# A change to a kernel

A Trainium2 kernel in raw Bass. Each change is traced through the code before it is run; then its result is given, and at the end why.

## The inputs

From the reference program:

~~~python
D_MODEL = 1024
BATCH = 1
SEQ = 256
DEPTH = 1
CHUNK = 64
Q_BLOCK = 128
A_HEADS = 8
A_HEAD_DIM = D_MODEL // 16
A_WIDTH = A_HEADS * A_HEAD_DIM
POOL_WINDOWS = (2, 4, 8, 16)
POOL_GROUPS = len(POOL_WINDOWS)
POOL_WIDTH = D_MODEL // 4
POOL_GROUP_DIM = POOL_WIDTH // POOL_GROUPS
CONV_WIDTH = D_MODEL // 4
CONV_K = 3
N_BRANCH = 3
MIX_WIDTH = A_WIDTH + POOL_WIDTH + CONV_WIDTH
D_FF = 4 * D_MODEL
RMS_EPS = 1e-6
NEG_INF = -1e30
IN_COLS = 3 * A_WIDTH + A_HEADS + POOL_WIDTH + 3 * CONV_WIDTH + N_BRANCH * D_MODEL
MIX_WIDTH_2 = D_MODEL
HEAD_DIM = 64
A_WIDTH_2 = D_MODEL // 4
B_WIDTH = D_MODEL // 2
C_WIDTH = D_MODEL // 4
A_HEADS_2 = A_WIDTH_2 // HEAD_DIM
B_HEADS = B_WIDTH // HEAD_DIM
C_GROUPS = C_WIDTH // HEAD_DIM
IN_COLS_2 = 2 * A_WIDTH_2 + 3 * B_WIDTH + 2 * C_WIDTH
CHUNK_2 = 128
MOBA_BLOCK = 256
MOBA_TOPK = 3
Q_BLK = 64
CONV_WIDTH_2 = 31
MEM_LEN = 256
X_HEADS = 4
X_HEAD_DIM = D_MODEL // X_HEADS
D_FF_2 = 4 * D_MODEL
EPS = 1e-6
def setup_inputs(seed=0):
    out = dict(first_inputs(seed))
    for name, value in second_inputs(seed + 1).items():
        if name != "x":
            out[name + "_2"] = value
    return out
def setup_inputs(seed=0):
    import zlib
    import numpy as np
    out = dict(_drawn_inputs(seed))
    spreads = {}
    factors = {'g_mix_post': 2.904,
     'g_ff_pre': 2.889,
     'g_ff_post': 3.222,
     'b_f': 64.0,
     'pool_scale': 2.904,
     'gate_ln_g_2': 14.076,
     'gate_ln_b_2': 35.165,
     'b_s_2': 25.903,
     'b_dw_2': 3.026,
     'conv_gn_b_2': 20.365,
     'conv_gn_g_2': 4.137,
     'post_ffn_g_2': 2.732}
    for name, (base, spread) in spreads.items():
        noise = np.random.default_rng([zlib.crc32(name.encode()), seed]).standard_normal(out[name].shape)
        drawn = base * np.exp(spread * noise) if base else spread * noise
        out[name] = __import__('jax').numpy.asarray(drawn.astype(out[name].dtype))
    for name, factor in factors.items():
        out[name] = (out[name] * factor).astype(out[name].dtype)
    return out
~~~

## The kernel

This version passes the check below. Parts that the changes do not touch are left out, as marked.

~~~python
from contextlib import ExitStack
import numpy as np
import concourse.bass as bass
import concourse.mybir as mybir
from concourse.alu_op_type import AluOpType as ALU
F32 = mybir.dt.float32
F32R = mybir.dt.float32r
ACT = mybir.ActivationFunctionType
AX = mybir.AxisListType
P = 128
D = 1024
S = 256
NT = S // P
KD = D // P
UK = 2
UN = 512
RING = 4
NEG = -1e30
EPS = 1e-6
NH, DH = 8, 64
XD = 256
WINDOWS = (2, 4, 8, 16)
TAPS3, TAPS31 = 3, 31
FF_STEPS = 8
# ... lines 25 to 30 stand in the diff
           ("conv_gn_g_2", 2), ("conv_gn_b_2", 2), ("gate_ln_g_2", 2), ("gate_ln_b_2", 2))
COL_AT = dict(zip([n for n, _ in COLUMNS], np.cumsum([0] + [k for _, k in COLUMNS]).tolist()))
N_COLS = sum(k for _, k in COLUMNS)
G_MEM, G_MIX, B_ADA, G_FF, G_MIX2, G_X2, G_FF2 = (COL_AT[n] for n in (
    "mem_g_2", "g_mix_pre", "b_ada", "g_ff_pre", "pre_mix_g_2", "pre_x_g_2", "pre_ffn_g_2"))
# ... lines 36 to 51 left out
ADA_FIRST, ADA_LATE, ADA_UNITS, ADA_RING, ADA_UNIT = 16, 40, 48, 6, 20
# ... lines 53 to 87 left out
    for c0 in (2048, 512, 1024):
# ... lines 89 to 97 left out
def ada_source(t, a):
    w = t["w_ada"][0]
    if a < ADA_FIRST:
        rows = w[bass.ds((a % RING) * UK * P, UK * P)]
# ... lines 102 to 114 left out
    def at(self, n):
        return self.sem, self.base + n
# ... lines 117 to 154 left out
        self.taken = shared.stage("hidden_taken", 2 * FF_STEPS - 2)
# ... lines 156 to 164 left out
class Signals:
    def __init__(self, new):
# ... lines 167 to 169 left out
        self.ada_used = new("ada_used")
        self.act_own, self.dve_own, self.pool_own = new("act_own"), new("dve_own"), new("pool_own")
        self.mem_in = new("mem_in")
# ... lines 173 to 179 stand in the diff
        self.ident_ok, self.upper_ok, self.mask_ok, self.dist_ok, self.consts_ok, self.wsT_ok, self.pad_zero = (
            new("ident_ok"), new("upper_f32_ok"), new("mask_ok"), new("dist_ok"), new("consts_ok"), new("wsT_ok"),
# ... lines 182 to 200 left out
        self.q_out, self.k_out = new("q_out"), new("k_out")
# ... lines 202 to 208 stand in the diff
        self.mixers_ps, self.mixers_hi, self.mixers_br = new("mixers_ps"), new("mixers_hi"), new("mixers_br")
        self.gates_out = new("gates_out")
        self.ff_shift_ps, self.ff_shift = new("ff_shift_ps"), new("ff_shift")
        self.merged_two = new("merged_two")
# ... lines 213 to 219 stand in the diff
        self.gate_var, self.gate_rstd, self.v_normed = new("gate_var"), new("gate_rstd"), new("gate_v_normed")
# ... lines 221 to 232 left out
class Memory:
    def __init__(self, nc, ctx):
        def sb(name, shape, dt=F32):
            return ctx.enter_context(nc.sbuf_tensor(name, [P] + shape, dt))
# ... lines 237 to 239 left out
        with nc.sbuf_tensor("ada_ring", [P, 2, UK, UN], F32) as ada_raw, nc.sbuf_tensor("ada_acc", [P, 4, UN], F32) as acc:
# ... lines 241 to 244 left out
        with nc.sbuf_tensor("h_f32", [P, KD, S], F32) as h_f32:
# ... lines 246 to 251 left out
        with nc.sbuf_tensor("mem_k", [P, KD, S], F32) as mem_k:
# ... lines 253 to 257 left out
        self.ada_late = self.qT[:, :, :].rearrange("p a s -> p (a s)")
        self.kT = sb("k_T", [4, S])
        self.v_tok = sb("v_tok", [NT, NH * DH])
        mix = self.mix = sb("mix", [KD, S])
# ... lines 262 to 268 stand in the diff
        self.mask = sb("mask", [S])
        self.dist = sb("neg_dist", [S])
        self.blockmean = sb("block_mean", [P])
        self.cols = sb("vector_columns", [N_COLS])
        self.half = sb("minus_half", [KD])
        self.adacol = sb("ada_cols", [32])
# ... lines 275 to 291 left out
        self.banks = ctx.enter_context(nc.psum_tensor("bank", [P, 8, UN], F32))
        self.bank = [self.banks[:, b, :] for b in range(8)]
# ... lines 294 to 324 left out
    def slot(self, u):
# ... lines 326 to 348 left out
    def then(self, ins):
        self.mark(ins)
        self.wait()
def parts():
    return [(e, tt, c0, c1) for e in range(2) for tt, (c0, c1) in enumerate(CUTS)]
def sp_program(nc, t, out, m, s):
# ... lines 355 to 361 left out
    def load_ada(a):
        slot = ada_slot(a)
# ... lines 364 to 367 left out
        dst = m.ada_raw[slot]
        for i, src in enumerate(ada_source(t, a)):
# ... lines 370 to 399 left out
def act_program(nc, t, m, s):
    act = nc.scalar
    own = Own(act, s.act_own)
    bank, cols, stat, mix, gates = m.bank, m.cols, m.stat, m.mix, m.gates
# ... lines 404 to 412 left out
    def square_sum(turn, tt, src, junk=m.junk):
# ... lines 414 to 419 left out
    def gain_hi(turn, gain, dst, pairs=range(KD // 2), ps=m.chunk_ps, single=None):
# ... lines 421 to 433 left out
        for dst, done in ((m.h_hi, turn.hi), (m.h_f32, turn.made)):
# ... lines 435 to 447 left out
    def load_row(dst, name, sem, c0=0):
        act.dma_start(dst, t[name][0:1, c0:c0 + D].broadcast_to([P, D])).then_inc(sem, DMA)
# ... lines 450 to 461 left out
        for e, tt, c0, c1 in parts():
# ... lines 463 to 469 left out
        for e, tt, c0, c1 in parts():
# ... lines 471 to 479 left out
    act.dma_start(cols[:, :], t["columns"]).then_inc(s.cols_in, DMA)
    act.wait_ge(s.cols_in, DMA)
    act.activation(m.silu_c[:, :], cols[:, 0:KD], ACT.Silu).then_inc(s.silu_ok, 1)
    for tt in range(NT):
        act.wait_ge(s.x_in[tt], DMA)
# ... lines 485 to 516 left out
    after(14)
    act.wait_ge(s.fl_neg, 1)
# ... lines 519 to 526 stand in the diff
            if step == at + 1:
                exponentials(s.att1, g, m.soft1[g])
# ... lines 529 to 539 left out
    for c in range(6):
        for j in range(RING):
# ... lines 542 to 559 left out
            if i == 13:
                act.wait_ge(s.mixers_ps, 1)
                act.wait_ge(s.conv_ok, 1)
                act.activation(m.br_hi[:, 4, :], bank[7][:, 0:S], ACT.Copy, scale=cols[:, C_POOL:C_POOL + 1])
                act.activation(m.br_hi[:, 5, :], bank[7][:, S:2 * S], ACT.Copy,
# ... lines 565 to 574 stand in the diff
            act.copy(two(m.h_hi, 4 * n + 2 * i), m.merged_ps(n, i)).then_inc(s.merged_hi, 1)
    for j in range(2 * RING):
        after(BRANCH + j)
        if j < NT:
            if j == 0:
                act.wait_ge(s.mem_in, DMA)
# ... lines 581 to 598 left out
    act.wait_ge(s.ff_cols, 2)
# ... lines 600 to 612 left out
    def feed_forward(f, post, beside=None):
# ... lines 614 to 647 left out
        for i in range(FF_STEPS - 1):
            last = i == FF_STEPS - 2
# ... lines 650 to 693 left out
    for u0, dst, sem, b0 in ((Q2, m.qT, s.q2_out, 2), (K2, m.kT, s.k2_out, 0)):
# ... lines 695 to 705 left out
        if step in (1, 2, 8, 9):
            g = (1, 2, 8, 9).index(step)
            exponentials(a, g, m.soft2[g])
        if step in (2, 3):
            normalize(a, step - 2, m.soft2[step - 2])
        if step in (4, 5, 13):
# ... lines 712 to 722 left out
        if step in (13, 15):
# ... lines 724 to 828 left out
    def tile_gain(tt, b):
        act.wait_ge(s.tile_turned, 2 * tt + b + 1)
        for k in range(4 * b, 4 * b + 4):
            act.activation(m.h_hi[:, k, tt * P:tt * P + P], m.tile_ps(tt, k), ACT.Copy,
                           scale=cols[:, G_FF2 + k:G_FF2 + k + 1]).then_inc(s.tile_hi, 1)
# ... lines 834 to 840 left out
def dve_program(nc, m, s):
    dve = nc.vector
    own = Own(dve, s.dve_own)
    bank, cols, stat, mix, gates = m.bank, m.cols, m.stat, m.mix, m.gates
# ... lines 845 to 851 left out
    def ada():
# ... lines 853 to 859 left out
        acc = m.ada_acc[:, at:at + n, :].rearrange("p a n -> p (a n)") if a < ADA_LATE else m.ada_late
        slot, loads = ada_slot(a), ada_loads(a)
        w = m.ada_raw[slot][:, k, :] if n == 1 else m.ada_raw[slot].rearrange("p k n -> p (k n)")
        if k == 0:
            dve.wait_ge(s.ada_in[slot], loads * DMA)
        if kc == 0:
# ... lines 866 to 872 stand in the diff
                dve.wait_ge(s.ada_used, a)
            else:
                own.wait()
            ins = dve.scalar_tensor_tensor(out=acc, in0=w, scalar=m.silu_c[:, kc:kc + 1], in1=acc, op0=ALU.mult,
                                           op1=ALU.add)
        if k == 0 and n == 1 and a != ADA_DIRECT[0]:
            own.mark(ins)
        else:
            ins.then_inc(s.ada_used, 1)
# ... lines 882 to 893 left out
    def gain_lo(turn, gain, dst_hi, dst_lo, pairs=range(KD // 2), ps=m.chunk_ps, single=None):
# ... lines 895 to 900 left out
    def shifted(turn, gain, shift, k):
        if k % 2 == 0:
            dve.wait_ge(*turn.hi.at(k + 2))
        dve.tensor_scalar(m.h_f32[:, k, :], m.chunk_ps(k), gain[:, k:k + 1], shift[:, k:k + 1], ALU.mult,
                          ALU.add).then_inc(turn.made.sem, 1)
# ... lines 906 to 912 left out
    def take_half(u_end, b, dst, sem):
        dve.wait_ge(s.used, u_end)
        dve.tensor_copy(dst, bank[b][:, :]).then_inc(sem, 1)
    def take_lo(hi_done, b0, hi, dst, sem, n=0):
        for i in range(2):
            dve.wait_ge(hi_done, n + i + 1)
            dve.tensor_tensor(pair(dst, 2 * i), bank[b0 + i][:, :], as_f32(pair(hi, 2 * i)), ALU.subtract).then_inc(sem, 1)
# ... lines 920 to 942 stand in the diff
        if factor is None:
            ins = dve.tensor_tensor(m.norm[:, tt, cs], bank[b][:, :], row[:, cs], ALU.mult)
        else:
            ins = dve.scalar_tensor_tensor(out=m.norm[:, tt, cs], in0=bank[b][:, :], scalar=factor[:, tt:tt + 1],
                                           in1=row[:, cs], op0=ALU.mult, op1=ALU.mult)
        ins.then_inc(post.scaled.sem, 1)
    def post_add(post, tt, width):
        dve.wait_ge(*post.scaled.at(post.nth(1, tt)))
        dve.wait_ge(*post.rstd.at(tt + 1))
        for n in range(D // width):
            cs = slice(n * width, n * width + width)
            dve.scalar_tensor_tensor(out=m.x[:, tt, cs], in0=m.norm[:, tt, cs], scalar=stat[:, 28 + tt:29 + tt],
                                     in1=m.x[:, tt, cs], op0=ALU.mult, op1=ALU.add).then_inc(post.x.sem, 1)
    def take_scores(a, g, b0, b1, soft, forget):
        dve.wait_ge(*a.scores.at(g + 1))
        mx, negmx, _ = m.pair_stats(g)
        for e, tt, c0, c1 in parts():
            src = bank[b1 if e else b0][:, c0:c1]
# ... lines 961 to 971 left out
        for e, tt, c0, c1 in parts():
# ... lines 973 to 985 left out
    def split_to_branch(src, tile, n, done):
        ks = slice(tile, tile + n)
        own.then(dve.tensor_copy(m.br_hi[:, ks, :], src))
        dve.tensor_tensor(m.br_lo[:, ks, :], src, as_f32(m.br_hi[:, ks, :]), ALU.subtract).then_inc(done, 1)
# ... lines 990 to 1062 left out
        ins = dve.tensor_tensor(m.fl[:, tt, :], bank[4][:, tt * NH:tt * NH + NH], m.bf_row[:, :], ALU.add)
# ... lines 1064 to 1077 left out
    def attention1(step):
        if step == 1:
            rows = slice(0, 2 * NH)
            dve.wait_ge(s.cum_ps, 1)
            dve.wait_ge(s.consts_ok, 1)
# ... lines 1083 to 1085 left out
            dve.scalar_tensor_tensor(out=m.key_sums[rows, :], in0=as_f32(m.key_round[rows, :]),
                                     scalar=m.low_rows[rows, :], in1=bank[7][rows, 0:S], op0=ALU.mult,
                                     op1=ALU.add).then_inc(s.key_sums, 1)
            dve.wait_ge(s.cum_out, 1)
            dve.wait_ge(s.mask_ok, 1)
        for g, at in enumerate(ATT1_AT):
# ... lines 1092 to 1096 left out
        for g, at in enumerate(ATT1_AT):
# ... lines 1098 to 1104 left out
    for c in range(6):
        for j in range(RING):
            i = RING * c + j
# ... lines 1108 to 1117 stand in the diff
                    ins = dve.scalar_tensor_tensor(out=m.br_lo[:, 4 + tile, :], in0=bank[7][:, tile * S:tile * S + S],
                                                   scalar=cols[:, C_POOL + tile:C_POOL + tile + 1],
# ... lines 1120 to 1130 left out
    for n in range(2):
        for br, (units, banks) in enumerate(zip(((0, 1), (2,), (3,)), BRANCH_BANKS[n])):
            for j in units:
                u = BRANCH + RING * n + j
                if j == units[-1]:
# ... lines 1136 to 1141 left out
                    for i in range(2 if br else 0):
# ... lines 1143 to 1145 left out
                        acc = pair(m.h_f32, 4 * n + 2 * i)
                        dve.tensor_tensor(acc, acc, pair(gates, KD * br + 4 * n + 2 * i),
                                          ALU.add).then_inc(s.merged_sum if br == 2 else s.merged_two, 1)
                after(u)
                if n and j == 1:
                    merged_lo(0)
    for j in range(RING):
# ... lines 1153 to 1164 stand in the diff
    after(OUT + RING)
    after(OUT + RING + 1)
    scale_rows(s.ff1t, 0, m.x)
    post_scale(s.post1, 1, 1, OUT_BANKS[1][1], m.rows[:, 0, :])
    post_add(s.post1, 1, D)
# ... lines 1170 to 1172 left out
    dve.wait_ge(s.ff_cols, 2)
# ... lines 1174 to 1183 left out
    dve.wait_ge(s.small_in, SMALL_LOADS * DMA)
    for tile in range(2):
        row = m.bs_row[:, tile, :]
        ins = dve.scalar_tensor_tensor(out=row, in0=bank[3][:, tile * P:tile * P + P],
# ... lines 1188 to 1195 stand in the diff
                for i in range(2):
                    dve.wait_ge(*f.out.at(2 * j + i + 1))
                    h = m.hid[:, 2 * i:2 * i + 2, :]
                    dve.tensor_tensor(h, h, m.banks[:, banks[i]:banks[i] + 2, 0:S],
                                      ALU.add).then_inc(f.taken.sem, 1)
            for i in range(2):
                dve.wait_ge(*(f.taken.at(2 * j + i - 1) if j else f.out.at(i + 1)))
# ... lines 1203 to 1230 left out
        for i in range(FF_STEPS - 1):
            last = i == FF_STEPS - 2
# ... lines 1233 to 1239 left out
            for q in range(RING):
                after(u + RING + q)
                if beside:
                    beside(i, q)
            if not last:
                hidden_lo(i + 1, 0)
            u += 2 * RING
        if post.order is BY_HALF:
            for q in range(RING):
                if q % 2:
                    n = q // 2
                    for tt in range(NT):
                        post_scale(post, n, tt, 4 + 2 * n + tt, row)
# ... lines 1253 to 1279 left out
    def conv_taps(n):
        for _ in range(n):
            k, tile = taps[0] // 2, taps[0] % 2
            taps[0] += 1
            done = (s.taps0, s.taps1)[tile]
# ... lines 1285 to 1289 left out
            else:
                dve.wait_ge(done, k)
                ins = dve.scalar_tensor_tensor(out=m.conv_y2[:, tile, :], in0=m.pad_u[:, tile, k:k + S], scalar=w,
                                               in1=m.conv_y2[:, tile, :], op0=ALU.mult, op1=ALU.add)
            ins.then_inc(done, 1)
# ... lines 1295 to 1329 left out
        if step in (0, 1, 6, 7):
            g = (0, 1, 6, 7).index(step)
            take_scores(a, g, pair_bank(g), pair_bank(g) + 1, m.soft2[g], False)
        if step in (2, 3, 9, 10):
# ... lines 1334 to 1341 left out
        if step in (13, 15):
# ... lines 1343 to 1423 left out
        if step in (6, 7):
# ... lines 1425 to 1460 left out
def pool_program(nc, t, m, s):
    pool = nc.gpsimd
    own = Own(pool, s.pool_own)
    stat, mix, gates, cols = m.stat, m.mix, m.gates, m.cols
# ... lines 1465 to 1472 left out
        ins = rstd(stat[:, tt:tt + 1], stat[:, 2 + tt:3 + tt], stat[:, 4 + tt:5 + tt], D)
# ... lines 1474 to 1478 left out
    def norm_both(turn):
        pool.wait_ge(*turn.squares.at(NT))
        rstd(stat[:, 0:2], stat[:, 2:4], m.r_token, D).then_inc(turn.rstd.sem, 1)
# ... lines 1482 to 1486 left out
    def post_rstd(post, tt, c=1.0 / D):
        pool.wait_ge(*post.squares.at(post.nth(1, tt)))
        dst = stat[:, 28 + tt:29 + tt]
        own.then(pool.tensor_scalar(stat[:, 26 + tt:27 + tt], stat[:, 21 + 2 * tt:22 + 2 * tt], c,
                                    stat[:, 24 + tt:25 + tt], ALU.mult, ALU.add))
        ins = pool.tensor_tensor(dst, stat[:, 26 + tt:27 + tt], m.half[:, 0:1], ALU.pow)
# ... lines 1493 to 1500 left out
    then_sem(pool.affine_select(out=m.ident[:, :], in_=m.ident[:, :], compare_op=ALU.not_equal, fill=1.0, base=0,
                                pattern=[[-1, P]], channel_multiplier=1), s.ident_ok, 1)
    own.then(pool.memset(m.half[:, :], -0.5))
    then_sem(pool.memset(m.ones[:, :], 1.0), s.ones_ok, 1)
    norm_rows(s.xm)
    def load_small(dst, src):
        pool.dma_start(dst, src).then_inc(s.small_in, DMA)
# ... lines 1508 to 1515 left out
    then_sem(pool.affine_select(out=m.dist[:, :], in_=m.dist[:, :], compare_op=ALU.is_ge, fill=NEG, base=P,
# ... lines 1517 to 1522 stand in the diff
    own.then(pool.memset(m.blockmean[0:64, 0:64], 1.0 / 64))
# ... lines 1524 to 1531 left out
    then_sem(pool.memset(m.pad_u[:, :, :], 0.0), s.consts_ok, 1)
    pool.wait_ge(s.used, 3 * RING - 1)
    fl_at = 3 * NH * DH
    pool.dma_start(m.w_fl[:, :, :], t["w_in"][0][:, fl_at:fl_at + NH].rearrange("(k p) n -> p k n",
                                                                                p=P)).then_inc(s.fl_in, DMA)
    pool.dma_start(m.bf_row[:, :], t["b_f"][0:1, :].broadcast_to([P, NH])).then_inc(s.fl_in, DMA)
# ... lines 1538 to 1540 left out
    for g in range(4):
        c = 64 * (g % 2)
        pool.dma_start(m.wpool[c:c + 64, g // 2, c:c + 64], t["w_pool"][0][g]).then_inc(s.wpool_in, DMA)
    pool.wait_ge(s.small_in, SMALL_LOADS * DMA)
# ... lines 1545 to 1549 left out
    for tile in range(2):
# ... lines 1551 to 1553 left out
        src = m.pad_u[:, tile, 0:padw + S]
        bufs = (m.win_a, m.win_b)
        for step in range(2 * tile + 2):
            shift = 2 ** step
            rows = slice(64, P) if step == 2 * tile + 1 else slice(0, P)
            dst = bufs[step % 2]
# ... lines 1560 to 1563 left out
            src = dst
        for rows, buf in ((slice(0, 64), low), (slice(64, P), src)):
# ... lines 1566 to 1608 left out
def pe_program(nc, m, s):
    pe = nc.tensor
    bank, mix = m.bank, m.mix
    free = {}
    def claim(*banks):
        for b in banks:
            if b in free:
                pe.wait_ge(*free.pop(b))
# ... lines 1617 to 1622 left out
        slot = m.slot(u)
# ... lines 1624 to 1638 left out
    def lead_tokens(u, k0, x_hi, x_lo, outs, first, last, turn, claims):
        pe.wait_ge(s.hi_done, u + 1)
        slot = m.slot(u)
        for k in range(UK):
# ... lines 1643 to 1650 left out
            for tt in reversed(range(NT)):
                tok = slice(tt * P, tt * P + P)
                pe.matmul(outs[tt], x_hi[:, k0 + k, tok], m.lo[:, slot, k, :], start=False, stop=False,
                          skip_group_check=True)
# ... lines 1655 to 1661 left out
    def split_features(u, j, x_hi, x_lo, b0, beside=None):
        pe.wait_ge(s.hi_done, u + 1)
        slot = m.slot(u)
# ... lines 1665 to 1676 left out
    def unit_features(u, k0, x_hi, x_lo, banks, first, last, tiles=4, beside=None):
        pe.wait_ge(s.lo_done, u + 1)
        slot = m.slot(u)
# ... lines 1680 to 1688 left out
    def unit_both(u, k0, x_both, tops, first, last):
        pe.wait_ge(s.lo_done, u + 1)
        slot = m.slot(u)
# ... lines 1692 to 1699 left out
    def unit_tokens(u, k0, x_hi, x_lo, outs, first, last, cols=slice(0, UN), start_first=True, beside=None,
                    tiles=range(NT)):
        pe.wait_ge(s.lo_done, u + 1)
        slot = m.slot(u)
# ... lines 1704 to 1721 left out
    def features(u, j, x_hi, x_lo, b0, beside=None):
        unit_features(u, UK * j, x_hi, x_lo, (b0, b0 + 1), j == 0, j == RING - 1, beside=beside).then_inc(s.used, 1)
    def leading(u, j, x_hi, x_lo, b0, turn):
        lead_features(u, UK * j, x_hi, x_lo, (b0, b0 + 1), j == 0, j == RING - 1, turn).then_inc(s.used, 1)
    def tokens(u, k0, x_hi, x_lo, b0, first, last, beside=None):
        unit_tokens(u, k0, x_hi, x_lo, (bank[b0][:, :], bank[b0 + 1][:, :]), (first,) * NT,
                    (last,) * NT, beside=beside).then_inc(s.used, 1)
# ... lines 1729 to 1731 left out
    def transposes(turn, src, tt, chunks, ps=m.chunk_ps):
# ... lines 1733 to 1745 left out
    def turn_x(turn, post):
        claim(4, 5, 6, 7)
        for tt in range(NT):
# ... lines 1749 to 1768 stand in the diff
        for j in range(RING):
            if n == 0:
                features(u + j, j, m.memT_hi, m.memT_lo, b0, beside=beside if j == RING - 1 else None)
            else:
                tokens(u + j, UK * j, m.memT_hi, m.memT_lo, b0, j == 0, j == RING - 1)
            if j == RING - 1:
                done, c = (s.mem_keys, 1) if n == 0 else (s.mem_values, 2 * n - 4)
# ... lines 1776 to 1783 left out
    pe.wait_ge(s.x_in[0], DMA)
# ... lines 1785 to 1791 left out
    def norm_columns(q, b):
        claim(b)
        pe.wait_ge(s.ada_used, RING * q + RING)
        ada_columns(q, 1, b).then_inc(s.mix_cols_ps, 1)
        free[b] = s.mix_cols, 2 * q + 1
    def next_columns(q):
        def beside(i):
# ... lines 1799 to 1801 left out
    def forget_logits(i):
        if i == 0:
            claim(4)
            pe.wait_ge(s.fl_in, 2 * DMA)
# ... lines 1806 to 1812 left out
    def cumulative():
# ... lines 1814 to 1821 left out
        rows = slice(0, 2 * NH)
# ... lines 1823 to 1825 left out
        free[6], free[7] = (s.cum_out, 1), (s.key_sums, 1)
    def first_sums(b, chunk, w, rhs, first, last):
        for i in range(2):
            c = (2 * i + chunk) * P
            mm = pe.matmul(bank[b][:, i * P:i * P + P], w[:, c:c + P], rhs, start=first and i == 0, stop=last,
                           skip_group_check=True)
# ... lines 1832 to 1840 left out
    for b, chunk, done in ((6, 0, s.first_cols_ps), (0, 1, s.mix_cols_ps)):
        first_sums(b, chunk, m.ada_acc[:, 0, :], m.ones[:, :], False, True).then_inc(done, 1)
    free[0], free[6] = (s.mix_cols, 1), (s.first_cols, 1)
    run_up(1)
    for q in range(RING):
        for j, i in enumerate(FIRST_SLABS):
# ... lines 1847 to 1854 left out
            else:
                beside = None
                if j == RING - 1:
                    beside = next_columns(q + 1) if q < RING - 1 else forget_logits
# ... lines 1859 to 1861 left out
    free[5] = s.v_sum, 4
    free[2] = free[3] = s.k_out, 2
    free[6] = free[7] = s.mixA_out, 2
    def scores(a, g, banks, forget=False):
        for e, tt, c0, c1 in parts():
            rows = slice(64 * e, 64 * e + 64)
# ... lines 1868 to 1873 left out
        free[banks[0]] = free[banks[1]] = a.logits.at(g + 1)
    def add_sums(a, g, banks, i):
        e, tt, c0, c1 = parts()[i]
        head = 2 * g + e
        mm = pe.matmul(bank[banks[e]][:, c0:c1], m.pick[:, head:head + 1].to_broadcast([P, P]),
                       m.key_sums[:, 0:c1 - c0], start=False, stop=True, skip_group_check=True)
# ... lines 1880 to 1888 left out
        free[banks[0]] = free[banks[1]] = a.probT.at(g + 1)
# ... lines 1890 to 1900 left out
        free[b] = a.br.at(g + 1)
    def beside1(step):
        here = ATT1_AT.index(step) if step in ATT1_AT else None
        turn = ATT1_AT.index(step - 5) if step - 5 in ATT1_AT else None
        turned = ATT1_AT.index(step - 6) if step - 6 in ATT1_AT else None
        if here is None and turn is None and turned is None:
            return None
        def beside(i):
            if i == 0 and turned is not None:
                if turned == 0:
                    pe.wait_ge(s.v_sum, 4)
                attend(s.att1, turned, 6, m.turned1[turned])
            if i == 1 and turn is not None:
                turn_prob(s.att1, turn, (6, 7), m.soft1[turn])
            if here is None:
                return
            if i == 0:
                claim(4, 5)
                if here == 0:
                    pe.wait_ge(s.q_out, 2)
                    pe.wait_ge(s.k_out, 2)
                    pe.wait_ge(s.key_sums, 1)
                    pe.wait_ge(s.pick_ok, 1)
                scores(s.att1, here, (4, 5), True)
# ... lines 1925 to 1946 stand in the diff
    claim(0, 1)
    for j in range(RING):
        features(MIX_B + j, j, m.h_hi, m.h_lo, 0, beside=beside1(j))
        attention1(j)
    free[0] = free[1] = s.mixB_out, 2
    for c in range(6):
        b0 = 2 * ((c + 1) % 2)
        claim(b0, b0 + 1)
# ... lines 1955 to 1966 stand in the diff
                pe.wait_ge(s.wpool_in, 4 * DMA)
# ... lines 1968 to 1999 left out
    def turn_last(i):
        if i == 1:
            turn_merged(1, 1)
    claim(*OUT_BANKS[0])
# ... lines 2004 to 2010 stand in the diff
            claim(2 * j + 2, 2 * j + 3)
# ... lines 2012 to 2022 left out
                mm.then_inc(s.post1.ahead.sem, 1)
# ... lines 2024 to 2034 stand in the diff
            for k in range(4 * n, 4 * n + 4):
                ins = pe.transpose(m.tile_ps(tt, k), m.x[:, tt, k * P:k * P + P], m.ident[:, :])
            ins.then_inc(s.tile_turned, 1)
        def product(tt, k, x, w, start=False, stop=False):
            return pe.matmul(bank[tt][:, :], x[:, k, tt * P:tt * P + P], w[:, m.slot(u0 + k // UK), k % UK, :], start=start,
                             stop=stop, skip_group_check=True)
        def rounded(tt, chunks, w):
            pe.wait_ge(s.hi_done if w is m.hi else s.lo_done, u0 + chunks[0] // UK + 1)
# ... lines 2043 to 2061 left out
        free[4] = free[5] = s.tile_lo, KD
        free[6] = free[7] = s.tile_lo, 2 * KD
# ... lines 2064 to 2081 left out
    def feed_forward(f, t, post, beside=None):
        def second_slab(step, tile0):
            pe.wait_ge(*f.made.at(step + 1))
            for q in range(RING):
                if step == 0 and q == 2:
                    pe.wait_ge(*f.taken.at(2))
# ... lines 2088 to 2108 left out
        for i in range(FF_STEPS - 1):
            if i:
                claim(0, 1, 2, 3)
                pe.wait_ge(*f.taken.at(2 * i))
# ... lines 2113 to 2121 left out
        else:
            pe.wait_ge(*f.made.at(FF_STEPS))
# ... lines 2124 to 2128 left out
                    elif q % 2:
                        mm.then_inc(post.ahead.sem, 1)
# ... lines 2131 to 2137 stand in the diff
            pe.wait_ge(*s.mem.lo.at(KD))
        tall_features(MEM_KE + tt, tt, m.memT_hi, m.memT_lo, 2)
# ... lines 2140 to 2148 left out
        free[3] = s.gate_rows, 1
# ... lines 2150 to 2163 left out
    memory_slab(MEM_K0, 0, 2, beside=turn_in2)
# ... lines 2165 to 2167 left out
    free[0], free[1] = (s.glu, 1), (s.glu_sig, 1)
# ... lines 2169 to 2171 left out
    free[2] = free[3] = s.q2_out, 2
# ... lines 2173 to 2175 left out
    free[0] = free[1] = s.k2_out, 2
# ... lines 2177 to 2188 left out
    def gate_mix():
# ... lines 2190 to 2192 left out
        for h in range(4):
            for tt in range(NT):
                c0 = (h // 2) * S + tt * P
# ... lines 2196 to 2198 left out
        free[2] = s.gate_mixed, 1
# ... lines 2200 to 2213 left out
        free[5] = s.conv_var, 1
# ... lines 2215 to 2224 left out
        free[5] = s.conv_scaled, 1
    def follow(step):
        if step in (0, 1, 6, 7):
# ... lines 2228 to 2232 left out
        if step in (4, 5, 11, 13):
            turn2((4, 5, 11, 13).index(step))
        if step in (13, 15):
# ... lines 2236 to 2252 left out
        first, last = j == 0, j == RING - 1
# ... lines 2254 to 2296 left out
        free[b] = s.cross.exp.at(h + 1)
    def cross_turn(h):
        claim(6)
        pe.wait_ge(*s.cross.prob.at(h + 1))
        for kt in range(NT):
            for tt in range(NT):
                c0 = kt * S + tt * P
                ins = pe.transpose(bank[6][:, c0:c0 + P], m.cross_prob[h][:, tt, kt * P:kt * P + P], m.ident[:, :])
        ins.then_inc(s.cross.turned.sem, 1)
        free[6] = s.cross.probT.at(h + 1)
# ... lines 2307 to 2315 left out
        free[7] = s.cross.br.at(h + 1)
# ... lines 2317 to 2331 left out
    for c in range(2):
        b0 = 2 - 2 * c
# ... lines 2334 to 2375 left out
def kernel(**inputs):
# ... lines 2377 to 2380 left out
    for name in _INS:
        a = np.ascontiguousarray(inputs[name])
        arrays[f"in_{name}"] = a
        aps[name] = nc.dram_tensor(f"in_{name}", a.shape, mybir.dt.from_np(a.dtype), kind="ExternalInput").ap()
# ... lines 2385 to 2390 stand in the diff
        aps[name] = nc.dram_tensor(f"in_{name}", a.shape, F32, kind="ExternalInput").ap()
# ... lines 2392 to 2394 left out
~~~

## The check

Each version is built for the chip and then run in the instruction-level simulator with its race detector on. The run must end, and the outputs must be finite and agree with the reference within bounds. A version can fail by a data race, a semaphore race, a deadlock, NaN or inf, wrong values, a read of memory that it has not written, or a refusal by the build. The simulator fills memory that was never written with NaN and refuses most reads of bytes that still belong to an earlier tile.

## Change 1, to the kernel above

~~~diff
--- before.py
+++ after.py
@@ -25,6 +25,10 @@
 FF_LEAD, FF_NEXT, FF_BANKS = (0,), (2, 6), (0, 2)
 CUTS = ((0, P), (P, P + S))
 DMA = 16
+BLOCK = 32
+FOLD_BANK = 3
+GATE_M, FF_SHIFT, FF_SCALE, GATE_F = range(4)
+ROWS = (("b_ada", 2), ("g_mix_post", 0), ("b_ada", 5), ("g_ff_post", 0))
 SMALL_LOADS = 5
 COLUMNS = (("c", 8), ("mem_g_2", 8), ("g_mix_pre", 8), ("b_ada", 48), ("g_ff_pre", 8), ("pre_mix_g_2", 8),
            ("pre_x_g_2", 8), ("pre_ffn_g_2", 8), ("w_dw_2", 62), ("conv_w", 6), ("pool_scale", 2), ("b_dw_2", 2),
@@ -173,7 +177,8 @@
         self.cols_in, self.small_in, self.wpool_in = new("cols_in"), new("small_in"), new("w_pool_in")
         self.fl_in = new("forget_weights_in")
         self.x_in = [new("x_in0"), new("x_in1")]
-        self.mix_rows_in, self.ff_rows_in = new("mix_rows_in"), new("ff_rows_in")
+        self.row_cols_in = new("row_columns_in")
+        self.ada_turned, self.ada_part = new("ada_blocks_turned"), new("ada_part_sums")
         self.post_mix_row_in, self.post_x_row_in, self.post_ff_row_in = (
             new("post_mix_row_in"), new("post_x_row_in"), new("post_ff_row_in"))
         self.out_done = new("out_done")
@@ -202,7 +207,7 @@
         self.fl_ps, self.fl_out, self.fl_neg, self.fl_ln, self.nlogf = (
             new("fl_ps"), new("fl_out"), new("fl_neg"), new("fl_ln"), new("nlogf"))
         self.cum_ps, self.cum_out, self.key_sums = new("cum_ps"), new("cum_out"), new("cum_by_keys")
-        self.gate_row_ps, self.gate_row = new("gate_m_row_ps"), new("gate_m_row")
+        self.gate_row_ps, self.gate_row = new("gate_m_cols_ps"), new("gate_m_row")
         self.mixA_out, self.mixB_out = new("mixA_out"), new("mixB_out")
         self.pooled, self.conv_ok = new("pooled"), new("conv_ok")
         self.conv_in, self.conv_tap = new("conv_in"), new("conv_tap")
@@ -213,7 +218,7 @@
         self.gated, self.merged_sum, self.merged_turned, self.merged_hi, self.merged_lo = (
             new("gated"), new("merged_sum"), new("merged_turned"), new("merged_hi"), new("merged_lo"))
         self.ff_cols_ps, self.ff_cols = new("ff_cols_ps"), new("ff_cols")
-        self.ff_row_ps, self.ff_row = new("gate_f_row_ps"), new("gate_f_row")
+        self.ff_row_ps, self.ff_row = new("gate_f_cols_ps"), new("gate_f_row")
         self.glu, self.glu_sig = new("glu"), new("glu_sig")
         self.q2_out, self.k2_out, self.v2_out = new("q2_out"), new("k2_out"), new("v2_out")
         self.gelu_u, self.gelu_v, self.u_ok = new("gelu_u_in"), new("gelu_v"), new("gelu_u")
@@ -262,7 +267,10 @@
         soft = sb("softmax", [2, 384])
         probT = self.probT = sb("prob_T", [2, 512])
         self.rows = sb("post_rows", [2, D])
-        self.rowtmp = sb("row_tmp", [D])
+        self.ada_turned = sb("ada_blocks_turned", [D])
+        self.ada_part = sb("ada_part_sums", [4, BLOCK])
+        self.row_cols = sb("row_columns", [2, 2, BLOCK])
+        self.fold = sb("block_fold", [P])
         self.pad_u = sb("pad_u", [2, 30 + S])
         self.ident = sb("ident", [P])
         self.ones = sb("ones", [P])
@@ -519,8 +527,7 @@
     own.then(act.activation(m.tmp16[:, 1, :], m.tmp16[:, 0, :], ACT.Exp))
     act.activation(m.tmp16[:, 0, :], m.tmp16[:, 1, :], ACT.Ln, bias=1.0).then_inc(s.fl_ln, 1)
     take_half(16, 6, pair(mix, 0), s.mixA_out)
-    load_row(m.rows[:, 0, :], "b_ada", s.mix_rows_in, 2 * D)
-    load_row(m.rowtmp[:, :], "g_mix_post", s.mix_rows_in)
+    act.dma_start(m.row_cols[:, :, :, :], t["row_columns"]).then_inc(s.row_cols_in, DMA)
     after(15)
     def attention1(step):
         for g, at in enumerate(ATT1_AT):
@@ -565,10 +572,6 @@
                                scale=cols[:, C_POOL + 1:C_POOL + 2]).then_inc(s.mixers_hi, 1)
                 act.copy(m.br_hi[:, 6:8, :], m.conv_y1).then_inc(s.mixers_hi, 1)
                 act.dma_start(m.mem, t["mem_2"][0].rearrange("(a p) d -> p a d", p=P)).then_inc(s.mem_in, DMA)
-        if c == 3:
-            act.wait_ge(s.gate_row, 4)
-            load_row(m.rows[:, 1, :], "b_ada", s.ff_rows_in, 5 * D)
-            load_row(m.rowtmp[:, :], "g_ff_post", s.ff_rows_in)
     def merged_hi(n):
         for i in range(2):
             act.wait_ge(s.merged_turned, 2 * n + i + 1)
@@ -866,7 +869,7 @@
             if a in (ADA_FIRST, ADA_FIRST + KD):
                 dve.wait_ge(s.mix_cols_ps, RING)
             if a == ADA_FIRST + 2 * KD:
-                dve.wait_ge(s.gate_row_ps, 1)
+                dve.wait_ge(s.ada_turned, 1)
             ins = dve.tensor_scalar(acc, w, m.silu_c[:, 0:1], None, ALU.mult)
         else:
             if k == 0:
@@ -920,23 +923,39 @@
     def keys_lo(n, k):
         dve.wait_ge(s.mem_keys_hi, n + 1)
         dve.tensor_tensor(pair(m.mem_k_lo, k), bank[2][:, :], as_f32(pair(m.mem_k_hi, k)), ALU.subtract).then_inc(s.mem_keys, 1)
-    def ada_columns(ps_ok, done, b, n, at, b_at, gain=None):
-        dve.wait_ge(ps_ok, 8)
-        dve.tensor_tensor(m.adacol[:, at:at + n], bank[b][:, 0:n], cols[:, B_ADA + b_at:B_ADA + b_at + n],
-                          ALU.add).then_inc(done, 1)
+    def ada_turn(n):
+        dve.wait_ge(s.ada_used, ADA_FIRST + KD * (n + 1))
+        if n:
+            dve.wait_ge(s.ada_part, n)
+        acc = m.ada_acc[:, 2 * (n % 2):2 * (n % 2) + 2, :].rearrange("p a n -> p (a n)") if n < GATE_F else m.ada_late
+        dve.transpose(m.ada_turned[:, :], acc).then_inc(s.ada_turned, 1)
+    def ada_sum(n):
+        dve.wait_ge(s.ada_turned, n + 1)
+        dve.tensor_reduce(m.ada_part[:, n, :], m.ada_turned[:, :].rearrange("p (j c) -> p j c", c=BLOCK), AX.X,
+                          ALU.add).then_inc(s.ada_part, 1)
+    def folded_columns(ps_ok, done, b, c0, at, b_at, gain=None):
+        dve.wait_ge(ps_ok, 1)
+        for a in range(P // BLOCK):
+            rows = slice(a * BLOCK, a * BLOCK + BLOCK)
+            src = bank[b][rows, c0:c0 + BLOCK].rearrange("p (k a) -> p k a", a=P // BLOCK)[:, :, a]
+            ins = dve.tensor_tensor(m.adacol[rows, at:at + KD], src, cols[rows, B_ADA + b_at:B_ADA + b_at + KD], ALU.add)
+        ins.then_inc(done, 1)
         if gain is not None:
             dve.wait_ge(done, 1)
-            last = m.adacol[:, at + n - KD:at + n]
-            dve.scalar_tensor_tensor(out=last, in0=last, scalar=1.0, in1=cols[:, gain:gain + KD], op0=ALU.add,
+            dst = m.adacol[:, at:at + KD]
+            dve.scalar_tensor_tensor(out=dst, in0=dst, scalar=1.0, in1=cols[:, gain:gain + KD], op0=ALU.add,
                                      op1=ALU.mult).then_inc(done, 1)
-    def ada_row(ps_ok, rows_in, done, dst, b0):
+    def folded_row(ps_ok, done, b, n, i):
         dve.wait_ge(ps_ok, 1)
-        dve.wait_ge(rows_in, 2 * DMA)
-        for i in range(2):
-            cs = slice(i * UN, i * UN + UN)
-            dve.tensor_tensor(dst[:, cs], dst[:, cs], bank[b0 + i][:, :], ALU.add).then_inc(done, 1)
-            dve.wait_ge(done, 2 * i + 1)
-            dve.tensor_tensor(dst[:, cs], dst[:, cs], m.rowtmp[:, cs], ALU.mult).then_inc(done, 1)
+        dve.wait_ge(s.row_cols_in, DMA)
+        part = m.ada_part[:, n, :]
+        dve.tensor_tensor(part, bank[b][:, 0:BLOCK], m.row_cols[:, i, 0, :], ALU.add).then_inc(done, 1)
+        dve.wait_ge(done, 1)
+        dve.tensor_tensor(part, part, m.row_cols[:, i, 1, :], ALU.mult).then_inc(done, 1)
+    def spread_row(done, n, i):
+        dve.wait_ge(done, 2)
+        dve.transpose(m.rows[:, i, :].rearrange("p (j c) -> p j c", c=BLOCK),
+                      m.ada_part[:, n, :].unsqueeze(2).to_broadcast([P, BLOCK, BLOCK])).then_inc(done, 1)
     def post_scale(post, n, tt, b, row, factor=None):
         dve.wait_ge(*post.squares.at(post.nth(n, tt)))
         cs = slice(n * UN, n * UN + UN)
@@ -1108,10 +1127,16 @@
             attention1(RING + i)
             after(GATES + i)
             attended1(RING + i)
-            if c == 4 and j == 2:
-                ada_columns(s.ff_shift_ps, s.ff_shift, 7, 8, 16, 24)
-            if c == 2 and j == 1:
-                ada_row(s.gate_row_ps, s.mix_rows_in, s.gate_row, m.rows[:, 0, :], 0)
+            if i in (9, 15, 19):
+                ada_turn((9, 15, 19).index(i))
+            if i in (10, 16, 19):
+                ada_sum((10, 16, 19).index(i))
+            if i == 21:
+                folded_columns(s.ff_shift_ps, s.ff_shift, FOLD_BANK, BLOCK, 16, 24)
+                folded_columns(s.ff_cols_ps, s.ff_cols, FOLD_BANK, 2 * BLOCK, 24, 32, G_FF)
+                folded_row(s.gate_row_ps, s.gate_row, FOLD_BANK, GATE_M, 0)
+            if i == 22:
+                spread_row(s.gate_row, GATE_M, 0)
             if i == 13:
                 dve.wait_ge(s.mixers_hi, 1)
                 for tile in range(2):
@@ -1153,12 +1178,11 @@
         if j in (2, 3):
             gain_lo(s.mem, cols[:, G_MEM:G_MEM + KD], m.memT_hi, m.memT_lo, range(2 * j - 4, 2 * j - 2))
         if j == RING - 1:
+            dve.wait_ge(s.gate_row, 3)
             for tt in range(NT):
                 post_scale(s.post1, 0, tt, OUT_BANKS[0][tt], m.rows[:, 0, :])
         if j == 1:
             merged_lo(1)
-        if j == 1:
-            ada_columns(s.ff_cols_ps, s.ff_cols, 3, 8, 24, 32, G_FF)
         after(OUT + j)
     post_scale(s.post1, 1, 0, OUT_BANKS[1][0], m.rows[:, 0, :])
     post_add(s.post1, 0, D)
@@ -1188,8 +1212,14 @@
                                        scalar=cols[:, C_LNB + tile:C_LNB + tile + 1], in1=row, op0=ALU.mult, op1=ALU.add)
     ins.then_inc(s.gate_rows, 1)
     def gate_row(step, q):
-        if (step, q) == (5, 1):
-            ada_row(s.ff_row_ps, s.ff_rows_in, s.ff_row, m.rows[:, 1, :], 0)
+        if (step, q) == (4, 3):
+            ada_turn(GATE_F)
+        if (step, q) == (5, 0):
+            ada_sum(GATE_F)
+        if (step, q) == (6, 2):
+            folded_row(s.ff_row_ps, s.ff_row, 0, GATE_F, 1)
+        if (step, q) == (6, 3):
+            spread_row(s.ff_row, GATE_F, 1)
     def feed_forward(f, post, row, width, beside=None):
         def take_hidden(j, banks):
             if j:
@@ -1517,6 +1547,12 @@
                                 pattern=[[-1, S]], channel_multiplier=1), s.dist_ok, 1)
     own.then(pool.memset(as_f32(m.pick[:, :]), 0.0))
     own.then(pool.memset(as_f32(m.key_sums[:, :]), 0.0))
+    block = m.fold[:, 0:BLOCK]
+    own.then(pool.tensor_tensor(block, m.ident[:, 0:BLOCK], m.ident[:, BLOCK:2 * BLOCK], ALU.add))
+    for a in (2, 3):
+        own.then(pool.tensor_tensor(block, block, m.ident[:, a * BLOCK:a * BLOCK + BLOCK], ALU.add))
+    for a in (1, 2, 3):
+        own.then(pool.tensor_copy(m.fold[:, a * BLOCK:a * BLOCK + BLOCK], block))
     own.then(pool.memset(m.low_rows[:, :], -1.0))
     own.then(pool.memset(m.low_rows[0:NH, :], 0.0))
     own.then(pool.memset(m.blockmean[:, :], 0.0))
@@ -1749,20 +1785,15 @@
             for n in range(2):
                 pe.wait_ge(*post.x.at(2 * tt + n + 1))
                 transposes(turn, m.x, tt, range(n * KD // 2, (n + 1) * KD // 2))
-    def ada_column(slot, b, i, done):
-        pe.matmul(bank[b][:, i:i + 1], m.ada_acc[:, slot + i // 4, i % 4 * P:i % 4 * P + P], m.ones[:, 0:1], start=True,
-                  stop=True, skip_group_check=True).then_inc(done, 1)
+    def ada_fold(n, out):
+        pe.wait_ge(s.ada_part, n + 1)
+        return pe.matmul(out, m.fold[:, :], m.ada_part[:, n, :],
+                         start=True, stop=True, skip_group_check=True)
     def ada_columns(slot, slabs, b):
         for i in range(slabs):
             for j in range(4):
                 mm = pe.matmul(bank[b][:, 4 * i + j:4 * i + j + 1], m.ada_acc[:, slot + i, j * P:j * P + P],
                                m.ones[:, 0:1], start=True, stop=True, skip_group_check=True)
-        return mm
-    def ada_row(slot, b0):
-        claim(b0, b0 + 1)
-        for i in range(2):
-            row = m.ada_late[:, i * UN:i * UN + UN] if slot is None else m.ada_acc[:, slot + i, :]
-            mm = pe.matmul(bank[b0 + i][:, :], m.ones[:, :], row, start=True, stop=True)
         return mm
     def memory_slab(u, n, b0, after=None, beside=None):
         claim(b0, b0 + 1)
@@ -1925,22 +1956,15 @@
             if i < 4:
                 add_sums(s.att1, here, (4, 5), i)
         return beside
-    def ff_shift(i):
+    def fold_three(i):
         if i == 0:
-            claim(7)
-            pe.wait_ge(s.ada_used, 32)
-        ada_column(2, 7, 2 * i, s.ff_shift_ps)
-        ada_column(2, 7, 2 * i + 1, s.ff_shift_ps)
-        if i == 3:
-            free[7] = s.ff_shift, 1
-    def ff_cols(i):
-        if i == 0:
-            claim(3)
-            pe.wait_ge(s.ada_used, 40)
-        ada_column(0, 3, 2 * i, s.ff_cols_ps)
-        ada_column(0, 3, 2 * i + 1, s.ff_cols_ps)
-        if i == 3:
-            free[3] = s.ff_cols, 1
+            b = FOLD_BANK
+            claim(b)
+            pe.wait_ge(s.consts_ok, 1)
+            ada_fold(GATE_M, bank[b][:, 0:BLOCK]).then_inc(s.gate_row_ps, 1)
+            ada_fold(FF_SHIFT, bank[b][:, BLOCK:2 * BLOCK]).then_inc(s.ff_shift_ps, 1)
+            ada_fold(FF_SCALE, bank[b][:, 2 * BLOCK:3 * BLOCK]).then_inc(s.ff_cols_ps, 1)
+            free[b] = s.gate_row, 1
     def attention1(step):
         if step == 1:
             cumulative()
@@ -1955,12 +1979,8 @@
         for j in range(RING):
             i = RING * c + j
             tokens(GATES + i, UK * j, m.h_hi, m.h_lo, b0, j == 0, j == RING - 1,
-                   beside=ff_shift if (c, j) == (4, 2) else beside1(RING + i))
+                   beside=fold_three if i == 21 else beside1(RING + i))
             attention1(RING + i)
-            if c == 2 and j == 1:
-                pe.wait_ge(s.ada_used, 24)
-                ada_row(0, 0).then_inc(s.gate_row_ps, 1)
-                free[0], free[1] = (s.gate_row, 1), (s.gate_row, 3)
             if i == 13:
                 claim(7)
                 pe.wait_ge(s.pooled, 1)
@@ -2004,7 +2024,7 @@
     for j in range(RING):
         pe.wait_ge(s.merged_lo, j + 1)
         tokens(OUT + j, UK * j, m.h_hi, m.h_lo, OUT_BANKS[0][0], j == 0, j == RING - 1,
-               beside=(ff_cols, turn_last)[j] if j < 2 else None)
+               beside=turn_last if j == 1 else None)
         if j == 0:
             turn_merged(1, 0)
         if j in (1, 2):
@@ -2024,11 +2044,11 @@
     for n, tt in BY_HALF:
         free[OUT_BANKS[n][tt]] = s.post1.scaled.at(s.post1.nth(n, tt))
     def gate_row(step, q):
-        if (step, q) == (5, 1):
+        if (step, q) == (6, 1):
+            claim(0)
             pe.wait_ge(*s.ff1.taken.at(2 * step + 2))
-            pe.wait_ge(s.ada_used, ADA_UNITS)
-            ada_row(None, 0).then_inc(s.ff_row_ps, 1)
-            free[0], free[1] = (s.ff_row, 1), (s.ff_row, 3)
+            ada_fold(GATE_F, bank[0][:, 0:BLOCK]).then_inc(s.ff_row_ps, 1)
+            free[0] = s.ff_row, 1
     def first_slab_by_tile(u0, post):
         def turn(tt, n):
             pe.wait_ge(*post.x.at(2 * tt + n + 1))
@@ -2131,7 +2151,7 @@
         for n, tt in BY_HALF:
             free[4 + 2 * n + tt] = post.scaled.at(post.nth(n, tt))
         for b in range(4):
-            free[b] = f.taken.at(2 * FF_STEPS - 2)
+            free.setdefault(b, f.taken.at(2 * FF_STEPS - 2))
     def early_keys(tt):
         if tt == 0:
             claim(2)
@@ -2385,6 +2405,9 @@
     out = nc.dram_tensor("out", (1, S, D), F32, kind="ExternalOutput").ap()
     packed = {"columns": np.ascontiguousarray(np.concatenate([np.asarray(inputs[n]).reshape(-1, P)
                                                               for n, _ in COLUMNS]).T),
+              "row_columns": np.ascontiguousarray(np.tile(np.stack([np.asarray(inputs[n]).reshape(-1, D)[i].reshape(BLOCK, BLOCK).T
+                                                                    for n, i in ROWS], 1), (P // BLOCK, 1, 1))
+                                                  .reshape(P, 2, 2, BLOCK)),
               "w_s_T": np.ascontiguousarray(np.asarray(inputs["w_s_2"])[0].transpose(2, 0, 1))}
     for name, a in packed.items():
         arrays[f"in_{name}"] = a
~~~

### Trace

1. Hunks in order.
   - Constants: `BLOCK`, `FOLD_BANK = 3`, group indices 0..3, `ROWS`.
   - Semaphores: `row_cols_in`, `ada_turned` and `ada_part` replace the two row-load semaphores; two others only get new labels.
   - SBUF: `rowtmp` (4096 B) goes; `ada_turned` (4096), `ada_part` (512), `row_cols` (512) and `fold` (512) come, a growth of 1536 B per partition.
   - ACT: one DMA into `row_cols` replaces two row loads; the `c == 3` block, with its `gate_row, 4` wait, goes.
   - DVE: unit 32 now waits `ada_turned`. New helpers `ada_turn`, `ada_sum`, `folded_columns`, `folded_row`, `spread_row` are called at i = 9, 10, 15, 16, 19, 21, 22 and at feed-forward (4,3), (5,0), (6,2), (6,3). A wait `gate_row, 3` is added.
   - Pool: builds `fold`.
   - PE: `ada_fold`; `fold_three` at i = 21 in bank 3; gate row at (6,1) in bank 0; `setdefault` for banks 0..3.
   - Host: packs `row_columns`.

2. Arithmetic of the sum. For group accumulator acc[p, 1024], the transpose works in 32x32 blocks, as the Trainium skill's VectorE page describes for DVE transposes. So turned[32a+c, 32j+r] = acc[32a+r, 32j+c]. The reduce over the inner 32 gives part[32a+c, j], the sum over r. `fold` starts as `ident[:, 0:32] + ident[:, 32:64]`, then adds blocks 2 and 3: entry (k, c) is 1 where k%32 == c, and it is copied to three more column blocks. The matmul gives out[m, j] = y[32j + m%32]. The full 128-row sum is therefore replicated in four partition blocks.

3. Columns. `adacol[p, k]` must be y[128k+p]. With p = 32a+c that is y[32(4k+a)+c], column j = 4k+a. `rearrange("p (k a) -> p k a", a=4)[:, :, a]` picks exactly that, shape [32, 8]. Destination, bank and `cols` rows all start at 32a, so the quadrants agree, and only one input is in PSUM.

4. Does the single increment after four quadrant instructions cover the first three? By the VectorE page's held rule, an instruction whose output starts in another quadrant than the previous output starts only when every earlier Vector instruction has finished. The fourth thus starts after the first three have ended, and `ff_cols` reaches 1 for the columns and 2 for the gain. The printed waits `s.ff_cols, 2` are met.

5. Rows. `row_cols[p, i, w, j]` comes from v.reshape(32,32).T, that is v[32j+c], stacked on axis 1 and tiled four times: shape [128,4,32] reshaped to (128,2,2,32). i = 0 holds b_ada row 2 and g_mix_post; i = 1 holds b_ada row 5 and g_ff_post. `spread_row` transposes a broadcast: out[32a+r, j, c] = part[32a+c, j], which is row value 32j+c on every partition. Input and output are both 32x32 per partition, fp32 in SBUF. The Trainium skill does not say that a step-0 input is barred from the DVE transpose.

6. Accumulator slots. Turn 0 reads `ada_acc[0:2]` (units 16-23), turn 1 `[2:4]` (24-31), turn 2 `[0:2]` (32-39), turn 3 `ada_late` (40-47). These match the removed reads `ada_row(0, 0)`, `ada_column(2, ...)`, `ada_column(0, ...)` and `ada_row(None, 0)`. Unit 32 overwrites `[0:2]` only after `ada_turned` >= 1. `ada_turned` itself is rewritten only after `ada_part` >= n.

7. Can DVE wait on its own future? Turn 0 needs `ada_used` 24 at i = 9. The old DVE code waited there, after `after(GATES + 9)`, for a PE result that needed 24, so 24 are issued by then. Turn 1 needs 32 at i = 15 and turn 2 needs 40 at i = 19. The old code only shows 32 by i = 18 and 40 by OUT+1. The lines that call `ada()` are left out. If unit a rides stream unit a and GATES is 20, then 40 is reached exactly at i = 19, and unit 32 falls at i = 12, after turn 0. A slower pace would deadlock. This stays open.

8. Bank 3 at i = 21. c = 5, so b0 = 2*(6%2) = 0 and the unit writes banks 0 and 1; c = 4 wrote 2 and 3. `claim(b)` waits for whatever frees bank 3. `pe.wait_ge(s.consts_ok, 1)` comes after the Pool's `fold` chain, in which each step is waited. `ada_part` 1, 2, 3 were issued at i = 10, 16, 19.

9. Is there a bank collision? DVE's first reader waits only `ff_shift_ps` 1, the second matmul, while the third still writes columns 64:96 of the same bank; the PSUM page calls such an overlap an error. What stands before the reader is `after(GATES + 21)`. Its body is left out. With four slots, a split of unit u+4 has to follow the use of unit u, and `used` is incremented on the unit's returned matmul while `beside(0)` is issued inside that unit; matmuls complete in program order. On that reading all three folds are complete. The reliance is on unprinted lines, but a ring of RING = 4 leaves little alternative.

10. Release of bank 3: `free[b] = s.gate_row, 1`. DVE issues the shift columns, scale columns, then the `folded_row` add that increments `gate_row`. The gain op between them waits `ff_cols` 1, so the column reads have finished, and the add is the last bank read. `gate_row` then runs 1, 2, 3, and `post_scale` is preceded by `gate_row, 3`.

11. Swapped `beside`. i = 18 regains `beside1(22)`; i = 21 loses `beside1(25)`. The loss matters only if 25, 20 or 19 is in ATT1_AT, whose line is left out. The turn steps are not printed.

12. Feed-forward. PE at (6,1) waits taken 2*6+2 = 14, equal to the declared total 2*FF_STEPS-2. The old (5,1) waited for 12, so the pattern shifts by one step. Nothing printed later in that feed-forward claims bank 0. DVE at (6,2) waits `ff_row_ps`, issued one q earlier. `spread_row` at (6,3) precedes the final `post_scale`; `post.squares` comes through ACT after PE's last step, which needs hidden work that DVE issues later.

13. `free.setdefault`. Are stale entries possible for banks 1..3? `claim(0, 1, 2, 3)` at i >= 1 pops them all, so the default sets `taken`; bank 0 keeps `ff_row, 1`, which follows taken 14. Turn 3 reads qT before PE's fold, and hence before Q2 refills it.

14. Space grows 1.5 KiB; the total cannot be formed. Any left-out use of `rowtmp`, or a wait for 8 on the `_ps` semaphores, cannot be seen.

15. Weighing. Algebra, slots, counts and releases close on printed lines. The riskiest new access is DVE's read of bank 3 beside the third fold, closed most likely by `after(GATES + i)`; next is the self-wait for 40 at i = 19, whose deadlock would come first if the unseen pace is slower. No certain fault is found, so the forecast is a pass.

Verdict before the run: it passes the check (chance of passing: 71 in 100).

### Result

The version failed with a data race.

~~~text
RaceCondition: Single-core race (core 0)
READ(post_rows) without proper synchronization with prior op WRITE(post_rows) which is DVE instruction #405, but this READ is only synchronized with DVE instructions through #403.
Prior Instruction I-2827 : DVE StreamTranspose wait:S[gate_f_row]>=2 out=[dt.float32@post_rows_set+1024:[[2048, 128], [1, 1024]]] in=[dt.float32@ada_part_sums_set+96:[[128, 128], [1, 32], [0, 32]]]  update:S[gate_f_row]++1
Current Instruction I-2831 : DVE TensorTensor wait:S[out_squares]>=5 out=[dt.float32@gates_set:[[6144, 128], [1, 512]]] in=[dt.float32@bank_set+2048:[[4096, 128], [1, 512]], dt.float32@post_rows_set+1024:[[2048, 128], [1, 512]]] op=AluOpType.mult  update:S[out_scaled]++1
~~~

## Trying a fix

The prior instruction is the `spread_row(s.ff_row, GATE_F, 1)` transpose at (6, 3), DVE #405: it waits `gate_f_row` 2, writes `post_rows` from +1024, which is `m.rows[:, 1, :]`, and raises the count to 3. The current instruction waits `out_squares` 5 and multiplies bank 4 by that row, so it is the first half of the first `post_scale` of feed-forward 1. It knows DVE only through #403. Change 1 put the write last and gave it an increment that no printed line awaits; issue order on one engine is not completion. A wait for 3 must stand between them. Row 0 already has `dve.wait_ge(s.gate_row, 3)`. Behind the spread, the wait covers every later reader, whichever branch of the left-out tail scales the row.

~~~diff
--- before.py
+++ after.py
@@ -1221,4 +1221,5 @@
         if (step, q) == (6, 3):
             spread_row(s.ff_row, GATE_F, 1)
+            dve.wait_ge(s.ff_row, 3)
     def feed_forward(f, post, row, width, beside=None):
         def take_hidden(j, banks):
~~~

The semaphore gets two increments from `folded_row` and one from the spread, so 3 is reached by instructions already issued, and the wait cannot deadlock. It orders both halves of the row for all later reads on DVE. No bytes or counts change. The remaining risk is a fault the race hid after feed-forward 1, such as a bank release through `free.setdefault` or a wrong row value; the printed algebra speaks against the latter. Chance of passing: 87 in 100.

The patched version passed the check.

The run confirms that a wait for 3 after the transpose removes the reported race and that the check finds no further fault behind it; the patched version was not run on a chip. The reported reader is the whole of the first `post_scale` call, which is one instruction over the first half of the row, and not the first half of that call. The patch cures the fault, since the wait is on the write's own increment. It keeps all of the change. The wait could also stand directly before the first `post_scale`.

## Why change 1 failed

Queue order and DRAIN do not make a same-engine read-after-write safe, as the Trainium skill's VectorE page says. Before the change the row was written at (5, 1), and later waits on DVE's own `f.taken` likely covered it. That page measured one intervening DVE op as enough. In the `BY_HALF` branch the pass at q = 0 runs before the first `post_scale`, and the line that ends it is left out; the other branch is left out too, and no printed line shows which of them feed-forward 1 takes, so harm on a chip is unclear.

The trace in hindsight. Step 12 failed: "`spread_row` at (6,3) precedes the final `post_scale`" took issue order on DVE as completion order, then spoke of `post.squares`, which never waits on the transpose. Its clause that PE's last step "needs hidden work that DVE issues later" gives no cover either: at step 6 `if not last:` skips `hidden_lo(i + 1, 0)`, and no hidden work is printed after (6, 3). The sign was in the change itself: it adds `dve.wait_ge(s.gate_row, 3)` before the other row's `post_scale`, and nothing of the kind for `ff_row`. Step 10 recorded the first of these waits and never looked for its twin. Nor does the held rule of step 4 help by anything printed: the operands of both instructions start at partition 0.

Step 5 checked the row's values but named no wait for its readers. The collision of step 9 and the self-wait of step 7 were left as risks; the patched version keeps those lines, and its run reported neither. That settles the self-wait, since DVE's in-order queue would have hung there in any run; it does not settle the collision on a chip.

To carry over. When a change moves the write of a buffer later on the Vector engine, past the waits that used to cover it, look before each reader for a wait on that write's own increment, or for another wait that is only met once the write has completed, and compare twin call sites: one guarded row beside an unguarded one is the sign.
